# A change to a kernel

A Trainium2 kernel in Tile. Each change is traced through the code before it is run; then its result is given, and at the end why.

## The inputs

From the reference program:

~~~python
D_MODEL = 1024
BATCH = 1
SEQ = 256
DEPTH = 1
RWKV_HEAD_DIM = 64
RWKV_DIM = D_MODEL // 2
RWKV_HEADS = RWKV_DIM // RWKV_HEAD_DIM
DECAY_RANK = 64
ICLR_RANK = 64
GATE_RANK = 128
GN_EPS = 64e-5
ATTN_HEAD_DIM = 64
ATTN_DIM = D_MODEL // 2
ATTN_HEADS = ATTN_DIM // ATTN_HEAD_DIM
MOBA_BLOCK = 256
MOBA_TOPK = 3
Q_BLOCK = 128
ROPE_THETA = 500000.0
ROPE_DIM = ATTN_HEAD_DIM // 4
NEG_INF = -1e30
N_BRANCHES = 2
N_EXPERTS = 32
TOP_K = 4
D_EXPERT = D_MODEL
SWIGLU_LIMIT = 7.0
SWIGLU_ALPHA = 1.702
EXPERT_ROW_BLOCK = 128
DEEPNORM_ALPHA = (2.0 * DEPTH) ** 0.25
DEEPNORM_BETA = (8.0 * DEPTH) ** -0.25
LN_EPS = 1e-5
RWKV_COLS = 3 * RWKV_DIM + DECAY_RANK + ICLR_RANK + GATE_RANK
ATTN_COLS = 3 * ATTN_DIM
GATE_COLS = N_BRANCHES * D_MODEL
IN_COLS = RWKV_COLS + ATTN_COLS + GATE_COLS
RWKV_SPLITS = (RWKV_DIM, 2 * RWKV_DIM, 3 * RWKV_DIM, 3 * RWKV_DIM + DECAY_RANK, 3 * RWKV_DIM + DECAY_RANK + ICLR_RANK)
kernel_name = 'rwkv7_moba_gated_hybrid_moe_block'
~~~

The reference program's inputs, by name, type and shape:

~~~text
x: float32 [1, 256, 1024]
ln1_g: float32 [1, 1024]
ln1_b: float32 [1, 1024]
ln2_g: float32 [1, 1024]
ln2_b: float32 [1, 1024]
w_in: float32 [1, 1024, 5376]
shift_mix: float32 [1, 1792]
decay_w0: float32 [1, 512]
decay_up: float32 [1, 64, 512]
iclr_a0: float32 [1, 512]
iclr_up: float32 [1, 64, 512]
gate_up: float32 [1, 128, 512]
k_k: float32 [1, 512]
k_a: float32 [1, 512]
r_k: float32 [1, 8, 64]
gn_g: float32 [1, 512]
gn_b: float32 [1, 512]
w_branch_rwkv: float32 [1, 512, 1024]
w_branch_attn: float32 [1, 512, 1024]
w_out: float32 [1, 1024, 1024]
router_w: float32 [1, 1024, 32]
router_b: float32 [1, 32]
expert_w_in: float32 [1, 32, 1024, 2048]
expert_b_in: float32 [1, 32, 2048]
expert_w_out: float32 [1, 32, 1024, 1024]
expert_b_out: float32 [1, 32, 1024]
~~~

## The kernel

This version passes the check below. Parts that the changes do not touch are left out, as marked.

~~~python
from contextlib import ExitStack
import numpy as np
import concourse.bass as bass
import concourse.tile as tile
from concourse import mybir
from concourse._compat import with_exitstack
F32 = mybir.dt.float32
F32R = mybir.dt.float32r
BF16 = mybir.dt.bfloat16
I32 = mybir.dt.int32
U8 = mybir.dt.uint8
AF = mybir.ActivationFunctionType
ALU = mybir.AluOpType
PSUM = bass.MemoryType.PSUM
P = 128
T = 256
NB = T // P
D = 1024
KD = D // P
HD = 64
RW = 512
E = 32
F = 1024
CAP = 64
TOPK = 4
ALPHA = 2.0 ** 0.25
LN_EPS = 1e-5
GN_EPS = 64e-5
DECAY_C = float(np.exp(np.float64(-0.5)))
SENT = 3.0e38
SUB = 16
LEVELS = (16, 32, 64)
RW_COLS = 1792
ATT0 = RW_COLS
GATE0 = RW_COLS + 1536
RING_A = 3
RING_B = 5
RING_C = 7
RING_D = 4
C_ID, C_ONE, C_CEN, C_PERM, C_COS, C_SIN, C_CAUS, C_EYE, C_MQ, C_LEV, C_END = 0, 128, 256, 384, 512, 768, 1024, 1280, 1536, 1540, 1796
M_SC, M_LEV, M_END = 0, 256, 256 + 256 * len(LEVELS)
# ... lines 42 to 45 left out
    same = (p[:, None] // HD) == (p[None, :] // HD)
# ... lines 47 to 71 left out
def hybrid_block_kernel(ctx: ExitStack, tc: tile.TileContext, A, out, dbg=None):
    nc = tc.nc
    dbg = dbg or {}
    def L(name):
        return A[name][0]
    const = ctx.enter_context(tc.tile_pool(name="const", bufs=1))
    ring_a = ctx.enter_context(tc.tile_pool(name="ring_a", bufs=RING_A))
    ident = const.tile([P, P], F32, name="ident")
    one_row = const.tile([1, P], F32, name="one_row")
    nc.gpsimd.memset(one_row, 1.0)
    iota = const.tile([P, CAP], F32, name="iota")
    nc.gpsimd.iota(iota, pattern=[[1, CAP]], base=1, channel_multiplier=0, allow_small_or_imprecise_dtypes=True)
    mx = ExitStack()
    mixp = mx.enter_context(tc.tile_pool(name="mixp", bufs=1))
    cf = mixp.tile([P, C_LEV], F32, name="cf")
    cm = mixp.tile([P, M_END], U8, name="cm")
# ... lines 88 to 90 left out
    wsp = mx.enter_context(tc.tile_pool(name="wsp", bufs=2))
    px_ctx = ExitStack()
    pg = px_ctx.enter_context(tc.tile_pool(name="pg", bufs=2, space=PSUM))
    pw = px_ctx.enter_context(tc.tile_pool(name="pw", bufs=4, space=PSUM))
    pa = px_ctx.enter_context(tc.tile_pool(name="pa", bufs=2, space=PSUM))
    tmp_ctx = ExitStack()
    tp = tmp_ctx.enter_context(tc.tile_pool(name="tp", bufs=1, side="right"))
    tp2 = tmp_ctx.enter_context(tc.tile_pool(name="tp2", bufs=2, side="right"))
    def work():
        return pw.tile([P, 512], F32, name="w")
    def awork():
        return pa.tile([P, 512], F32, name="a")
    nc.scalar.dma_start(out=ident, in_=A["cf"][:, 0:P])
    x_sb = ring_a.tile([P, 2048], F32, name="ring").rearrange("p (b d) -> p b d", b=NB)
# ... lines 105 to 109 left out
    def halves(t, k):
        return t[0].rearrange("p (k c) -> p k c", k=k), t[1].rearrange("p (k c) -> p k c", k=k)
    def split(raw, n=2, pool=True):
        hi = wsp.tile([P, 2048], F32R, name="wh")
        lo = wsp.tile([P, 2048], F32R, name="wl")
        s = 2048 // n
        for i in range(n):
            sl = slice(i * s, (i + 1) * s)
            nc.scalar.copy(out=hi[:, sl], in_=raw[:, sl])
            eng = nc.gpsimd if pool and i % 2 else nc.vector
            eng.tensor_tensor(out=lo[:, sl], in0=raw[:, sl], in1=hi[:, sl].bitcast(F32), op=ALU.subtract)
        return hi, lo
    def load(view, k):
        raw = ring_a.tile([P, 2048], F32, name="ring")
        nc.sync.dma_start(out=raw.rearrange("p (k c) -> p k c", k=k), in_=view)
        return raw
    def chunk(view, k):
        return halves(split(load(view, k)), k)
    def col_chunk(col):
        return chunk(w_in[:, :, col:col + 256], KD)
# ... lines 130 to 132 left out
    rows = mixp.tile([nvec, P], F32, name="rows")
# ... lines 134 to 136 left out
        src = L(n)
# ... lines 138 to 144 left out
    ups = tp.tile([P, RW], F32, name="ups")
    nc.sync.dma_start(out=ups[0:64, :], in_=L("decay_up"))
    nc.sync.dma_start(out=ups[64:128, :], in_=L("iclr_up"))
    gup = tp.tile([P, RW], F32, name="gup")
    nc.sync.dma_start(out=gup, in_=L("gate_up"))
    nc.sync.dma_start(out=cf[:, P:C_LEV], in_=A["cf"][:, P:C_LEV])
    lev_t = tp.tile([P, 2 * P], F32, name="rope_s")
# ... lines 152 to 157 left out
    eps_g = const.tile([P, 1], F32, name="eps_g")
    nc.gpsimd.memset(eps_g, GN_EPS)
    eps_l = const.tile([P, 1], F32, name="eps_l")
    nc.gpsimd.memset(eps_l, LN_EPS)
    reset = tp.tile([P, 4, 129], F32, name="reset")
    nc.gpsimd.memset(reset, 1.0)
    nc.gpsimd.memset(reset[:, :, 0:1], 0.0)
    sc_t = tp.tile([P, 8, 512], F32, name="sc_t")
    nc.vector.memset(sc_t, 0.0)
    blk = tp.tile([P, SUB, 32], F32, name="blk")
    nc.vector.memset(blk, 0.0)
    sigw = tp.tile([P, 4, 129], F32, name="sigw")
    nc.gpsimd.memset(sigw[:, :, 0:1], 0.0)
    xh = mixp.tile([P, KD, T], F32R, name="xh")
    xl = mixp.tile([P, KD, T], F32R, name="xl")
    for k2 in range(KD // 2):
        ps = work()
# ... lines 175 to 178 left out
        sl = slice(2 * k2, 2 * k2 + 2)
        psv = ps.rearrange("p (k t) -> p k t", k=2)
        nc.scalar.copy(out=xh[:, sl, :], in_=psv)
        nc.vector.tensor_tensor(out=xl[:, sl, :], in0=psv, in1=xh[:, sl, :].bitcast(F32), op=ALU.subtract)
    vec = mixp.tile([P, nvec], F32, name="vec")
    ps = work()
    nc.tensor.transpose(out=ps[:, 0:nvec], in_=rows, identity=ident[0:nvec, 0:nvec])
    nc.vector.tensor_copy(out=vec, in_=ps[:, 0:nvec])
    omm = mixp.tile([P, 14], F32, name="omm")
    nc.vector.tensor_scalar(out=omm, in0=vec[:, 0:14], scalar1=-1.0, scalar2=1.0, op0=ALU.mult, op1=ALU.add)
    omka = mixp.tile([P, 4], F32, name="omka")
    nc.vector.tensor_scalar(out=omka, in0=vec[:, V_KA:V_KA + 4], scalar1=-1.0, scalar2=1.0, op0=ALU.mult, op1=ALU.add)
    def vc(base, i):
        return vec[:, base + i:base + i + 1]
    def three(ps, a, b, first, last, same_first=True):
        nc.tensor.matmul(ps, lhsT=a[0], rhs=b[0], start=first, stop=False)
        nc.tensor.matmul(ps, lhsT=a[0], rhs=b[1], start=False, stop=False)
        nc.tensor.matmul(ps, lhsT=a[1], rhs=b[0], start=False, stop=last)
    def gemm_cm(w):
        ps = pg.tile([P, 512], F32, name="g")
        for c in range(2):
            for k in range(KD):
                cs = slice(c * P, (c + 1) * P)
                three(ps[:, c * T:(c + 1) * T], (w[0][:, k, cs], w[1][:, k, cs]), (xh[:, k, :], xl[:, k, :]), k == 0, k == KD - 1)
        return ps
    def gemm_tm(w):
        ps = pg.tile([P, 512], F32, name="g")
        for b in range(NB):
            for k in range(KD):
                bs = slice(b * P, (b + 1) * P)
                three(ps[:, b * 256:(b + 1) * 256], (xh[:, k, bs], xl[:, k, bs]), (w[0][:, k, :], w[1][:, k, :]), k == 0, k == KD - 1)
        return ps
    def shifted(ps, col, dst):
        for c in range(2):
            ct = col // P + c
            pc = ps[:, c * T:(c + 1) * T]
            nc.scalar.activation(out=dst[:, c, :], in_=pc, func=AF.Copy, scale=omm[:, ct:ct + 1])
            nc.vector.scalar_tensor_tensor(out=dst[:, c, 1:T], in0=pc[:, 0:T - 1], scalar=vec[:, ct:ct + 1], in1=dst[:, c, 1:T], op0=ALU.mult, op1=ALU.add)
    ps = gemm_cm(halves(split(lora, 4, False), KD))
    lo_t = tp.tile([P, 2, T], F32, name="lo_t")
# ... lines 219 to 221 left out
    yr = [mixp.tile([P, 4, T], F32R, name=n) for n in ("yrh", "yrl")]
    ya = [mixp.tile([P, 4, T], F32R, name=n) for n in ("yah", "yal")]
    def rwkv_half(hf):
        def t4(name, pool=tp):
            return pool.tile([P, 512], F32, name=name)
        def v3(t):
            return t.rearrange("p (c t) -> p c t", c=2)
        def v4(t):
            return t.rearrange("p (c t) -> p c t", c=4)
# ... lines 231 to 243 left out
        nc.scalar.copy(out=g_t, in_=psgt)
# ... lines 245 to 249 left out
        cum = tp.tile([P, 4, 129], F32, name="cum")
        nc.vector.tensor_tensor_scan(out=cum.rearrange("p b t -> p (b t)"), data0=reset.rearrange("p b t -> p (b t)"), data1=sigw.rearrange("p b t -> p (b t)"), initial=0.0, op0=ALU.mult, op1=ALU.add)
        rel = tp.tile([P, 4, 129], F32, name="rel")
        nc.vector.tensor_tensor(out=rel, in0=cum, in1=cum[:, :, 64:65].to_broadcast([P, 4, 129]), op=ALU.subtract)
        fs = tp.tile([P, 2], F32, name="fs")
# ... lines 255 to 265 left out
        ps = work()
        nc.tensor.matmul(ps, lhsT=bones, rhs=sq, start=True, stop=True)
# ... lines 268 to 277 left out
        ar = tp.tile([P, 4, 2, P], F32, name="ar")
# ... lines 279 to 288 left out
        ps = work()
        nc.tensor.matmul(ps, lhsT=bones, rhs=prod, start=True, stop=True)
        nc.vector.tensor_tensor(out=bon, in0=ps, in1=v_t, op=ALU.mult)
        vt = tp.tile([P, 4, P], F32, name="er")
        ps = work()
        for i in range(4):
            nc.tensor.transpose(out=ps[:, i * P:(i + 1) * P], in_=v4(v_t)[:, i, :], identity=ident)
        nc.scalar.copy(out=vt, in_=v4(ps))
        bkt = tp.tile([P, 2, 2, P], F32, name="ek")
        ps = work()
        for q, src in enumerate((bt, kt)):
# ... lines 300 to 302 left out
        nc.scalar.copy(out=bkt.rearrange("p q c n -> p (q c n)"), in_=ps)
        y_t = t4("ea")
        def lev(i, tr):
            o = M_LEV + i * 256 + (P if tr else 0)
            return cm[:, None, o:o + P].to_broadcast([P, 4, P])
# ... lines 308 to 318 left out
        xt = tp.tile([P, 8, P], F32, name="xt")
        xm = tp.tile([P, 8, P], F32, name="xm")
# ... lines 321 to 327 left out
        rows_t = tp.tile([P, SUB, 2, SUB], F32, name="ea")
        nc.vector.transpose(out=rows_t.rearrange("p t q s -> p (t q s)"), in_=blk.rearrange("p t c -> p (t c)"))
        pair = tp.tile([P, 2, SUB, SUB], F32, name="rel")
        nn, pr = pair[:, 0], pair[:, 1]
        nc.vector.tensor_tensor(out=nn, in0=rows_t[:, :, 0, :], in1=rows_t[:, :, 1, :], op=ALU.add)
        xb = tp.tile([P, SUB, SUB], F32, name="xb")
# ... lines 334 to 339 left out
        back = tp.tile([P, SUB, 32], F32, name="cum")
        nc.vector.transpose(out=back.rearrange("p t c -> p (t c)"), in_=rows_t.rearrange("p t q s -> p (t q s)"))
        for i in range(4):
            rs = slice(32 * i, 32 * i + 32)
            nc.scalar.copy(out=xt[rs, :, rs].rearrange("p u (q t) -> p u q t", q=2), in_=back[rs, :, 0:16].rearrange("p t (u q) -> p u q t", q=2))
        for c in range(2):
            ps = work()
            for u in range(4):
                nc.tensor.transpose(out=ps[:, u * P:(u + 1) * P], in_=xt[:, 4 * c + u, :], identity=ident)
            nc.scalar.copy(out=xm[:, 4 * c:4 * c + 4, :], in_=v4(ps))
        for li in range(len(LEVELS)):
            zts = []
            for c in range(2):
                zt = tp2.tile([P, 4, P], F32, name="zt")
                pz = work()
                for u in range(4):
                    nc.tensor.matmul(pz[:, u * P:(u + 1) * P], lhsT=sc_t[:, 4 * c + u, 0:P], rhs=xm[:, 4 * c + u, :], start=True, stop=True)
                nc.scalar.copy(out=zt, in_=v4(pz))
                zts.append(zt)
            for c in range(2):
                zt = zts[c]
                us = slice(4 * c, 4 * c + 4)
                pxt = work()
                for u in range(4):
                    nc.tensor.matmul(pxt[:, u * P:(u + 1) * P], lhsT=zt[:, u, :], rhs=xt[:, 4 * c + u, :], start=True, stop=True)
                if li < len(LEVELS) - 1:
                    px = work()
                    for u in range(4):
                        nc.tensor.matmul(px[:, u * P:(u + 1) * P], lhsT=xt[:, 4 * c + u, :], rhs=zt[:, u, :], start=True, stop=True)
                    nc.vector.copy_predicated(out=xm[:, us, :], mask=lev(li, False), data=v4(px))
                nc.vector.copy_predicated(out=xt[:, us, :], mask=lev(li, True), data=v4(pxt))
        s0s = [None, None]
        for b in range(NB):
            wss = []
            for c in range(2):
                i = 2 * c + b
                sc, s0 = sc_t[:, 4 * c:4 * c + 4, :], s0s[c]
                w_s = tp2.tile([P, P], F32, name="w_s")
                ps0 = work()
                pws = (ps0, work() if b else ps0)
                for h in range(2):
                    u = b * 2 + h
                    hs = slice(h * HD, (h + 1) * HD)
                    if b:
                        nc.tensor.matmul(pws[h][:, hs], lhsT=ar[hs, i, 0, :], rhs=s0[hs, :], start=True, stop=False)
                    nc.tensor.matmul(pws[h][:, hs], lhsT=sc[:, u, 256:384], rhs=vt[:, i, hs], start=not b, stop=True)
                    if b:
                        nc.scalar.copy(out=w_s[:, hs], in_=pws[h][:, hs])
                if not b:
                    nc.scalar.copy(out=w_s, in_=ps0[:, 0:P])
                wss.append(w_s)
            uss = []
            for c in range(2):
                u_s = tp2.tile([P, P], F32, name="u_s")
                ps = work()
                for h in range(2):
                    u = b * 2 + h
                    hs = slice(h * HD, (h + 1) * HD)
                    nc.tensor.matmul(ps[:, hs], lhsT=xt[:, 4 * c + u, :], rhs=wss[c][:, hs], start=True, stop=True)
                nc.scalar.copy(out=u_s, in_=ps[:, 0:P])
                uss.append(u_s)
            for c in range(2):
                i = 2 * c + b
                sc, u_s = sc_t[:, 4 * c:4 * c + 4, :], uss[c]
                if b == 0:
                    s0 = tp2.tile([P, HD], F32, name="s0")
                    ps = work()
                    for h in range(2):
                        hs = slice(h * HD, (h + 1) * HD)
                        nc.tensor.matmul(ps[hs, 0:HD], lhsT=bkt[:, 1, c, hs], rhs=vt[:, i, hs], start=True, stop=False)
                        nc.tensor.matmul(ps[hs, 0:HD], lhsT=bkt[:, 0, c, hs], rhs=u_s[:, hs], start=False, stop=True)
                    nc.vector.tensor_scalar(out=s0, in0=ps[:, 0:HD], scalar1=fs[:, c:c + 1], scalar2=None, op0=ALU.mult)
                    s0s[c] = s0
                s0 = s0s[c]
                ps = work()
                for h in range(2):
                    u = b * 2 + h
                    hs = slice(h * HD, (h + 1) * HD)
                    nc.tensor.matmul(ps[hs, 0:P], lhsT=vt[:, i, hs], rhs=sc[:, u, 384:512], start=True, stop=False)
                    if b:
                        nc.tensor.matmul(ps[hs, 0:P], lhsT=s0[hs, :], rhs=ar[hs, i, 1, :], start=False, stop=False)
                    nc.tensor.matmul(ps[hs, 0:P], lhsT=u_s[:, hs], rhs=sc[:, u, 128:256], start=False, stop=True)
                nc.scalar.copy(out=v4(y_t)[:, i, :], in_=ps[:, 0:P])
        psc, psv = work(), work()
        nc.tensor.matmul(psc, lhsT=centre, rhs=y_t, start=True, stop=True)
# ... lines 425 to 432 left out
        for c in range(2):
            j = 2 * hf + c
            cs = slice(c * T, (c + 1) * T)
            nc.scalar.activation(out=yn[:, cs], in_=yn[:, cs], func=AF.Identity, scale=vc(V_GG, j), bias=vc(V_GB, j))
        nc.vector.tensor_tensor(out=yn, in0=yn, in1=bon, op=ALU.add)
        nc.vector.tensor_tensor(out=yn, in0=yn, in1=g_t, op=ALU.mult)
        js = slice(2 * hf, 2 * hf + 2)
        nc.scalar.copy(out=yr[0][:, js, :], in_=v3(yn))
        nc.vector.tensor_tensor(out=yr[1][:, js, :], in0=v3(yn), in1=yr[0][:, js, :].bitcast(F32), op=ALU.subtract)
    def attention_half(hf):
        def rope(col, scale, name):
            ps = gemm_cm(col_chunk(col))
            s = tp.tile([P, 512], F32, name="rope_s")
            nc.scalar.activation(out=s, in_=ps, func=AF.Copy, scale=scale)
            pp = awork()
            nc.tensor.matmul(pp, lhsT=perm, rhs=s, start=True, stop=True)
            o = tp.tile([P, 2, T], F32, name=name)
            t2 = tp.tile([P, 2, T], F32, name="rope_t")
            nc.vector.tensor_tensor(out=o, in0=s.rearrange("p (c t) -> p c t", c=2), in1=cf[:, None, C_COS:C_COS + T].to_broadcast([P, 2, T]), op=ALU.mult)
            nc.vector.tensor_tensor(out=t2, in0=pp.rearrange("p (c t) -> p c t", c=2), in1=cf[:, None, C_SIN:C_SIN + T].to_broadcast([P, 2, T]), op=ALU.mult)
            nc.vector.tensor_tensor(out=o, in0=o, in1=t2, op=ALU.add)
            return o
        q = rope(ATT0 + hf * 256, 0.125, "aq")
        k = rope(ATT0 + 512 + hf * 256, 1.0, "ak")
        ps = gemm_tm(col_chunk(ATT0 + 1024 + hf * 256))
        va = tp.tile([P, NB, 256], F32, name="va")
        nc.scalar.copy(out=va, in_=ps.rearrange("p (b c) -> p b c", b=NB))
        for c in range(2):
            po = awork()
            for h in range(2):
# ... lines 463 to 466 left out
                sm = tp2.tile([P, 384], F32, name="sm", bufs=3)
                st = tp2.tile([P, 6], F32, name="st")
                nc.vector.tensor_tensor_reduce(out=sm[:, 0:P], in0=ps[:, 0:P], in1=cf[:, C_CAUS + P:C_CAUS + 2 * P], scale=1.0, scalar=-SENT, op0=ALU.add, op1=ALU.max, accum_out=st[:, 0:1])
                nc.vector.tensor_tensor_reduce(out=sm[:, P:384], in0=ps[:, P:384], in1=cf[:, C_CAUS:C_CAUS + 2 * P], scale=1.0, scalar=-SENT, op0=ALU.add, op1=ALU.max, accum_out=st[:, 1:2])
                nc.vector.tensor_scalar(out=st[:, 0:2], in0=st[:, 0:2], scalar1=-1.0, scalar2=None, op0=ALU.mult)
                nc.scalar.activation(out=sm[:, 0:P], in_=sm[:, 0:P], func=AF.Exp, bias=st[:, 0:1], accum_out=st[:, 2:3])
                nc.scalar.activation(out=sm[:, P:384], in_=sm[:, P:384], func=AF.Exp, bias=st[:, 1:2], accum_out=st[:, 3:4])
                nc.vector.reciprocal(out=st[:, 4:6], in_=st[:, 2:4])
                nc.vector.tensor_scalar(out=sm[:, 0:P], in0=sm[:, 0:P], scalar1=st[:, 4:5], scalar2=None, op0=ALU.mult)
                nc.vector.tensor_scalar(out=sm[:, P:384], in0=sm[:, P:384], scalar1=st[:, 5:6], scalar2=None, op0=ALU.mult)
                ps = awork()
                for i in range(3):
                    nc.tensor.transpose(out=ps[:, i * P:(i + 1) * P], in_=sm[:, i * P:(i + 1) * P], identity=ident)
                pt = tp2.tile([P, 384], F32, name="sm", bufs=3)
                nc.scalar.copy(out=pt, in_=ps[:, 0:384])
                vs = slice(c * P + h * HD, c * P + (h + 1) * HD)
                nc.tensor.matmul(po[hs, 0:P], lhsT=va[:, 0, vs], rhs=pt[:, 0:P], start=True, stop=True)
                nc.tensor.matmul(po[hs, P:T], lhsT=va[:, 0, vs], rhs=pt[:, P:2 * P], start=True, stop=False)
                nc.tensor.matmul(po[hs, P:T], lhsT=va[:, 1, vs], rhs=pt[:, 2 * P:384], start=False, stop=True)
            j = 2 * hf + c
            nc.scalar.copy(out=ya[0][:, j, :], in_=po[:, 0:T])
            nc.vector.tensor_tensor(out=ya[1][:, j, :], in0=po[:, 0:T], in1=ya[0][:, j, :].bitcast(F32), op=ALU.subtract)
    gates = mixp.tile([P, 16, T], F32, name="gates")
    def gate_chunk(i):
        ps = gemm_cm(col_chunk(GATE0 + i * 256))
        nc.scalar.activation(out=gates[:, 2 * i:2 * i + 2, :], in_=ps.rearrange("p (c t) -> p c t", c=2), func=AF.Sigmoid)
# ... lines 493 to 499 left out
    pers = ctx.enter_context(tc.tile_pool(name="pers", bufs=1, side="right"))
    ring_b = ctx.enter_context(tc.tile_pool(name="ring_b", bufs=RING_B, side="right"))
    if "yr" in dbg:
        for n, t in (("yr", yr), ("ya", ya)):
            s = ring_a.tile([P, 2048], F32, name="ring")[:, 0:1024].rearrange("p (j t) -> p j t", j=4)
            nc.vector.tensor_tensor(out=s, in0=t[0].bitcast(F32), in1=t[1].bitcast(F32), op=ALU.add)
            nc.sync.dma_start(out=dbg[n].rearrange("(j p) t -> p j t", p=P), in_=s)
        nc.sync.dma_start(out=dbg["gates"].rearrange("(j p) t -> p j t", p=P), in_=gates)
    late_ctx = ExitStack()
    late = late_ctx.enter_context(tc.tile_pool(name="late", bufs=2, side="right"))
    late1 = late_ctx.enter_context(tc.tile_pool(name="late1", bufs=1, side="right"))
    x1 = pers.tile([P, NB, D], F32, name="x1")
    r1 = pers.tile([P, NB, E], F32, name="r1")
    wt = pers.tile([P, NB, E], F32, name="wt")
    mk = pers.tile([P, NB, E], BF16, name="mk")
    cnt = pers.tile([1, 2], F32, name="cnt")
    cnt_i = pers.tile([1, 1], I32, name="cnt_i")
    tri = late1.tile([P, P], BF16, name="tri")
    nc.gpsimd.tensor_copy(out=tri, in_=cm[:, M_SC:M_SC + P])
    ones = late1.tile([P, P], BF16, name="ones")
    nc.gpsimd.memset(ones, 1.0)
    sel = pers.tile([3 * E, E], BF16, name="sel")
    for i in range(3):
        nc.vector.tensor_copy(out=sel[i * E:(i + 1) * E, :], in_=ident[0:E, 0:E])
    wbr = L("w_branch_rwkv").rearrange("(k p) c -> p k c", p=P)
    wba = L("w_branch_attn").rearrange("(k p) c -> p k c", p=P)
    mh = late1.tile([P, KD, T], F32R, name="mh")
    ml = late1.tile([P, KD, T], F32R, name="ml")
    for half in range(2):
        hs = slice(half * 512, (half + 1) * 512)
        wr = chunk(wbr[:, :, hs], 4)
        wa = chunk(wba[:, :, hs], 4)
        for dt in range(4):
            ds = slice(dt * P, (dt + 1) * P)
            di = half * 4 + dt
            ps = pg.tile([P, 512], F32, name="g")
            for q, (w, y) in enumerate(((wr, yr), (wa, ya))):
                for k in range(4):
                    three(ps[:, q * T:(q + 1) * T], (w[0][:, k, ds], w[1][:, k, ds]), (y[0][:, k, :], y[1][:, k, :]), k == 0, k == 3)
            m = late.tile([P, 2, T], F32, name="m")
            nc.vector.tensor_tensor(out=m, in0=ps.rearrange("p (q t) -> p q t", q=2), in1=gates[:, di::8, :], op=ALU.mult)
            nc.vector.tensor_tensor(out=m[:, 0, :], in0=m[:, 0, :], in1=m[:, 1, :], op=ALU.add)
            nc.scalar.copy(out=mh[:, di, :], in_=m[:, 0, :])
            nc.vector.tensor_tensor(out=ml[:, di, :], in0=m[:, 0, :], in1=mh[:, di, :].bitcast(F32), op=ALU.subtract)
    nc.sync.dma_start(out=x1, in_=x_in)
    g1 = late1.tile([P, D], F32, name="g1")
    b1 = late1.tile([P, D], F32, name="b1")
    nc.sync.dma_start(out=g1, in_=L("ln1_g").partition_broadcast(P))
    nc.sync.dma_start(out=b1, in_=L("ln1_b").partition_broadcast(P))
    rw = late1.tile([P, KD, E], F32, name="rw")
    nc.sync.dma_start(out=rw, in_=L("router_w").rearrange("(k p) e -> p k e", p=P))
    rb = late1.tile([P, E], F32, name="rb")
    nc.sync.dma_start(out=rb, in_=L("router_b").partition_broadcast(P))
    bp = pers.tile([3 * E, 2 * F], BF16, name="bp")
    bin_ = ring_b.tile([P, 2048], F32, name="ring")[0:E, :]
    nc.sync.dma_start(out=bin_, in_=L("expert_b_in"))
    wo = L("w_out").rearrange("(k p) c -> p k c", p=P)
    pacc = [[work() for _ in range(2)] for _ in range(NB)]
    def out_gemm(q, w, b):
        bs = slice(b * P, (b + 1) * P)
        for kk in range(2):
            k = 2 * q + kk
            for h in range(2):
                hs = slice(h * 512, (h + 1) * 512)
                three(pacc[b][h], (mh[:, k, bs], ml[:, k, bs]), (w[0][:, kk, hs], w[1][:, kk, hs]), k == 0, k == KD - 1)
# ... lines 565 to 569 left out
    for i in range(3):
        nc.scalar.copy(out=bp[i * E:(i + 1) * E, :], in_=bin_)
        if i < 2:
            nc.vector.tensor_tensor(out=bin_, in0=bin_, in1=bp[i * E:(i + 1) * E, :], op=ALU.subtract)
    for b in range(NB):
        for h in range(2):
            hs = slice(h * 512, (h + 1) * 512)
            nc.vector.scalar_tensor_tensor(out=x1[:, b, hs], in0=x1[:, b, hs], scalar=ALPHA, in1=pacc[b][h], op0=ALU.mult, op1=ALU.add)
    if "z" in dbg:
        nc.sync.dma_start(out=dbg["z"].rearrange("(b p) d -> p b d", p=P), in_=x1)
    mx.close()
    def layer_norm(z, g, b, dst, small):
        st = small.tile([P, 2, 6], F32, name="ln_st")
        mv = small.tile([P, 2], F32, name="ln_mv")
# ... lines 584 to 586 left out
        rs = small.tile([P, 1], F32, name="ln_rs")
        nc.scalar.activation(out=rs, in_=mv[:, 1:2], func=AF.Sqrt, bias=eps_l)
        nc.vector.reciprocal(out=rs, in_=rs)
        for h in range(2):
            hs = slice(h * 512, (h + 1) * 512)
            nc.vector.scalar_tensor_tensor(out=dst[:, hs], in0=z[:, hs], scalar=mv[:, 0:1], in1=g[:, hs], op0=ALU.subtract, op1=ALU.mult)
            nc.vector.scalar_tensor_tensor(out=dst[:, hs], in0=dst[:, hs], scalar=rs, in1=b[:, hs], op0=ALU.mult, op1=ALU.add)
    for b in range(NB):
        layer_norm(x1[:, b, :], g1, b1, x1[:, b, :], late)
        x1t = late.tile([P, KD, P], F32, name="x1t")
        for h in range(2):
            ps = work()
            for i in range(4):
                k = 4 * h + i
                nc.tensor.transpose(out=ps[:, i * P:(i + 1) * P], in_=x1[:, b, k * P:(k + 1) * P], identity=ident)
            nc.scalar.copy(out=x1t[:, 4 * h:4 * h + 4, :], in_=ps.rearrange("p (k t) -> p k t", k=4))
        ps = work()
        for k in range(KD):
            nc.tensor.matmul(ps[:, 0:E], lhsT=x1t[:, k, :], rhs=rw[:, k, :], start=k == 0, stop=k == KD - 1)
        lg = late.tile([P, E + 4], F32, name="lg")
        nc.vector.memset(lg[:, E:E + 4], SENT)
        nc.vector.tensor_tensor(out=lg[:, 0:E], in0=ps[:, 0:E], in1=rb, op=ALU.add)
        top = late.tile([P, 8], F32, name="top")
        nc.vector.max(out=top, in_=lg[:, 0:E])
        nc.vector.memset(top[:, TOPK:8], SENT)
        mr = late.tile([P, E + 4], F32, name="mr")
        nc.vector.match_replace(out=mr, in_to_replace=top, in_values=lg, imm_value=-SENT)
        msk = late.tile([P, E], F32, name="msk")
        nc.vector.tensor_tensor(out=msk, in0=mr[:, 0:E], in1=lg[:, 0:E], op=ALU.not_equal)
        nc.vector.tensor_copy(out=mk[:, b, :], in_=msk)
        nm = late.tile([P, 2], F32, name="nm")
        nc.vector.tensor_scalar(out=nm[:, 0:1], in0=top[:, 0:1], scalar1=-1.0, scalar2=None, op0=ALU.mult)
        nc.scalar.activation(out=mr[:, 0:E], in_=lg[:, 0:E], func=AF.Exp, bias=nm[:, 0:1])
        nc.vector.scalar_tensor_tensor(out=mr[:, 0:E], in0=mr[:, 0:E], scalar=1.0, in1=msk, op0=ALU.mult, op1=ALU.mult, accum_out=nm[:, 1:2])
        nc.vector.reciprocal(out=nm[:, 1:2], in_=nm[:, 1:2])
        nc.vector.tensor_scalar(out=wt[:, b, :], in0=mr[:, 0:E], scalar1=nm[:, 1:2], scalar2=None, op0=ALU.mult)
        ps = work()
        if b:
            nc.tensor.matmul(ps[:, 0:E], lhsT=ones, rhs=mk[:, 0, :], start=True, stop=False)
        nc.tensor.matmul(ps[:, 0:E], lhsT=tri, rhs=mk[:, b, :], start=not b, stop=True)
        nc.vector.scalar_tensor_tensor(out=r1[:, b, :], in0=ps[:, 0:E], scalar=1.0, in1=msk, op0=ALU.add, op1=ALU.mult)
    ps = work()
    for b in range(NB):
# ... lines 630 to 634 left out
    moe = ctx.enter_context(tc.tile_pool(name="moe", bufs=1))
    m2 = ctx.enter_context(tc.tile_pool(name="m2", bufs=2))
    ring_c = ctx.enter_context(tc.tile_pool(name="ring_c", bufs=RING_C))
    ring_d = ctx.enter_context(tc.tile_pool(name="ring_d", bufs=RING_D, side="right"))
    ph = ctx.enter_context(tc.tile_pool(name="ph", bufs=2, space=PSUM))
    py = ctx.enter_context(tc.tile_pool(name="py", bufs=1, space=PSUM))
    pt_ = ctx.enter_context(tc.tile_pool(name="pt", bufs=3, space=PSUM))
    def mwork():
        return pt_.tile([P, 512], F32, name="t")
    bo = ring_d.tile([P, 2048], F32, name="ring")[0:E, 0:D]
    nc.gpsimd.dma_start(out=bo, in_=L("expert_b_out"))
    acc = moe.tile([P, NB, D], F32, name="acc")
    def residual():
        wtt = moe.tile([E, NB, P], F32, name="wtt")
        ps = mwork()
        for b in range(NB):
            nc.tensor.transpose(out=ps[0:E, b * P:(b + 1) * P], in_=wt[:, b, :], identity=ident)
        nc.vector.tensor_copy(out=wtt, in_=ps[0:E, 0:T].rearrange("e (b t) -> e b t", b=NB))
        for b in range(NB):
            for h in range(2):
                hs = slice(h * 512, (h + 1) * 512)
                ps = mwork()
                nc.tensor.matmul(ps, lhsT=wtt[:, b, :], rhs=bo[:, hs], start=True, stop=True)
                nc.vector.scalar_tensor_tensor(out=acc[:, b, hs], in0=x1[:, b, hs], scalar=ALPHA, in1=ps, op0=ALU.mult, op1=ALU.add)
    ewi = L("expert_w_in").rearrange("e (k p) c -> e p k c", p=P)
    ewo = L("expert_w_out").rearrange("e (k p) c -> e p k c", p=P)
    slots = [ring_a] * RING_A + [ring_b] * RING_B + [ring_c] * RING_C + [ring_d] * RING_D
    nxt = [0]
    def stream(view):
        pool = slots[nxt[0] % len(slots)]
        nxt[0] += 1
        t = pool.tile([P, 2048], F32, name="ring")
        nc.sync.dma_start(out=t if len(view.shape) == 2 else t.rearrange("p (k c) -> p k c", k=view.shape[1]), in_=view)
        return t
    def one_hot(r, w, n, tag):
        oh = moe.tile([P, NB, n * CAP], F32, name="oh" + tag)
        ohw = moe.tile([P, NB, n * CAP], F32, name="ohw" + tag)
        for b in range(NB):
            o3 = oh[:, b, :].rearrange("p (e s) -> p e s", e=n)
            w3 = ohw[:, b, :].rearrange("p (e s) -> p e s", e=n)
            nc.vector.tensor_tensor(out=o3, in0=r[:, b, :][:, :, None].to_broadcast([P, n, CAP]), in1=iota[:, None, :].to_broadcast([P, n, CAP]), op=ALU.is_equal)
            nc.vector.tensor_tensor(out=w3, in0=o3, in1=w[:, b, :][:, :, None].to_broadcast([P, n, CAP]), op=ALU.mult)
        return oh, ohw
    def gather(oh, n, tag):
        ns = n * CAP
        xg = m2.tile([P, KD, ns], F32, name="xg" + tag)
        per = 512 // ns
        for k0 in range(0, KD, per):
            ps = mwork()
            for i in range(per):
                k = k0 + i
                for b in range(NB):
                    nc.tensor.matmul(ps[:, i * ns:(i + 1) * ns], lhsT=x1[:, b, k * P:(k + 1) * P], rhs=oh[:, b, :], start=b == 0, stop=b == NB - 1)
            nc.scalar.copy(out=xg[:, k0:k0 + per, :], in_=ps.rearrange("p (k s) -> p k s", k=per))
        return xg
    def scatter_weights(ohw, n, tag):
        ns = n * CAP
        ct = moe.tile([P, NB, P], F32, name="ct" + tag)
        ps = mwork()
        for b in range(NB):
            nc.tensor.transpose(out=ps[0:ns, b * P:(b + 1) * P], in_=ohw[:, b, :], identity=ident)
        nc.vector.tensor_copy(out=ct[0:ns], in_=ps[0:ns, 0:T].rearrange("s (b t) -> s b t", b=NB))
        return ct
    def swiglu(xg, sl, wi, sel_e):
        h = ph.tile([P, 2, 512], F32, name="h")
        se = m2.tile([3 * E, CAP], BF16, name="se")
        nc.vector.tensor_copy(out=se, in_=sel_e.to_broadcast([3 * E, CAP]))
        for q in range(2):
            for half in range(2):
                c0 = q * F + half * 512
                nc.tensor.matmul(h[half * CAP:(half + 1) * CAP, q, :], lhsT=se, rhs=bp[:, c0:c0 + 512], start=True, stop=False)
        for k in range(KD):
            for q in range(2):
                for half in range(2):
                    c0 = q * F + half * 512
                    nc.tensor.matmul(h[half * CAP:(half + 1) * CAP, q, :], lhsT=xg[:, k, sl], rhs=wi[k][:, c0:c0 + 512], start=False, stop=k == KD - 1)
        gm = moe.tile([P, 512], F32, name="gm")
        lc = moe.tile([P, 512], F32, name="lc")
        nc.vector.tensor_scalar(out=gm, in0=h[:, 0, :], scalar1=7.0, scalar2=None, op0=ALU.min)
        nc.scalar.activation(out=h[:, 0, :], in_=gm, func=AF.Sigmoid, scale=1.702)
        nc.vector.tensor_scalar(out=lc, in0=h[:, 1, :], scalar1=7.0, scalar2=-7.0, op0=ALU.min, op1=ALU.max)
        nc.vector.scalar_tensor_tensor(out=lc, in0=lc, scalar=1.0, in1=gm, op0=ALU.add, op1=ALU.mult)
        nc.vector.tensor_tensor(out=lc, in0=lc, in1=h[:, 0, :], op=ALU.mult)
        ps = mwork()
        for i in range(4):
            nc.tensor.transpose(out=ps[:, i * P:(i + 1) * P], in_=lc[:, i * P:(i + 1) * P], identity=ident)
        at = m2.tile([P, 4, 2, CAP], F32, name="at")
        nc.scalar.copy(out=at.rearrange("p i h s -> p (i h s)"), in_=ps)
        return at
    def down(at, wo_, yp, r0_):
        y = py.tile([P, 512], F32, name="y")
        for kf in range(KD):
            for dh in range(2):
                nc.tensor.matmul(y[dh * CAP:(dh + 1) * CAP, :], lhsT=at[:, kf % 4, kf // 4, :], rhs=wo_[kf // 2][:, (kf % 2) * D + dh * 512:(kf % 2) * D + (dh + 1) * 512], start=kf == 0, stop=kf == KD - 1)
        for dh in range(2):
            nc.scalar.copy(out=yp[r0_:r0_ + CAP, dh * 512:(dh + 1) * 512], in_=y[dh * CAP:(dh + 1) * CAP, :])
    def combine(ct, yp, ns):
        for b in range(NB):
            for h in range(2):
                hs = slice(h * 512, (h + 1) * 512)
                ps = mwork()
                nc.tensor.matmul(ps, lhsT=ct[0:ns, b, :], rhs=yp[0:ns, hs], start=True, stop=True)
                nc.vector.tensor_tensor(out=acc[:, b, hs], in0=acc[:, b, hs], in1=ps, op=ALU.add)
    def overflow():
        most = nc.values_load(cnt_i[0:1, 0:1], min_val=0, max_val=T, skip_runtime_bounds_check_because="a count of T tokens")
        with tc.If(most > CAP):
            with tc.For_i(0, E, 1) as ev:
                rc = m2.tile([P, NB, 1], F32, name="rc")
                wc = m2.tile([P, NB, 1], F32, name="wc")
                sc_ = m2.tile([3 * E, 1], BF16, name="sc_")
                nc.vector.tensor_copy(out=rc, in_=r1[:, :, bass.ds(ev, 1)])
                nc.vector.tensor_copy(out=wc, in_=wt[:, :, bass.ds(ev, 1)])
                nc.vector.tensor_copy(out=sc_, in_=sel[:, bass.ds(ev, 1)])
                for blk in range(1, T // CAP):
                    wi = [stream(ewi[bass.ds(ev, 1), :, k, :].rearrange("e p c -> (e p) c")) for k in range(KD)]
                    wo_ = [stream(ewo[bass.ds(ev, 1), :, 2 * q:2 * q + 2, :].rearrange("e p k c -> (e p) k c")) for q in range(4)]
                    nc.vector.tensor_scalar(out=rc, in0=rc, scalar1=-float(CAP), scalar2=None, op0=ALU.add)
                    oh, ohw = one_hot(rc, wc, 1, "")
                    xg = gather(oh, 1, "")
                    ct = scatter_weights(ohw, 1, "")
                    at = swiglu(xg, slice(0, CAP), wi, sc_)
                    yp = moe.tile([P, D], F32, name="yp")
                    down(at, wo_, yp, 0)
                    combine(ct, yp, CAP)
    def down_half(at, wo_, dh, yp, r0_):
        y = mwork()
        for kf in range(KD):
            for q in range(2):
                c0 = (kf % 4) * 512 + q * 256
                nc.tensor.matmul(y[q * CAP:(q + 1) * CAP, 0:256], lhsT=at[:, kf % 4, kf // 4, :], rhs=wo_[kf // 4][:, c0:c0 + 256], start=kf == 0, stop=kf == KD - 1)
        for q in range(2):
            dst = yp[r0_:r0_ + CAP, dh * 512 + q * 256:dh * 512 + (q + 1) * 256]
            src = y[q * CAP:(q + 1) * CAP, 0:256]
            if q:
                nc.vector.tensor_copy(out=dst, in_=src)
            else:
                nc.scalar.copy(out=dst, in_=src)
    for e in range(E):
        i = e % 2
        last = e == E - 1
        if e == E - 2:
            overflow()
            gb2 = slots[0].tile([P, 2048], F32, name="ring")
            nc.sync.dma_start(out=gb2[0:1, 0:D], in_=A["ln2_g"])
            nc.sync.dma_start(out=gb2[0:1, D:2 * D], in_=A["ln2_b"])
            for q in range(4):
                ps = mwork()
                nc.tensor.matmul(ps, lhsT=one_row, rhs=gb2[0:1, q * 512:(q + 1) * 512], start=True, stop=True)
                nc.scalar.copy(out=gb2[:, q * 512:(q + 1) * 512], in_=ps)
        if i == 0:
            es = slice(e, e + 2)
            oh, ohw = one_hot(r1[:, :, es], wt[:, :, es], 2, "")
            xg = gather(oh, 2, "")
        wi = [stream(ewi[e, :, k, :]) for k in range(KD)]
        if last:
            wo_ = [stream(ewo[e, :, 4 * q:4 * q + 4, dh * 512:(dh + 1) * 512]) for dh in range(2) for q in range(2)]
        else:
            wo_ = [stream(ewo[e, :, 2 * q:2 * q + 2, :]) for q in range(4)]
        at = swiglu(xg, slice(i * CAP, (i + 1) * CAP), wi, sel[:, e:e + 1])
        if i == 0:
            ct = scatter_weights(ohw, 2, "")
            yp = moe.tile([P, D], F32, name="yp")
        if e == 0:
            residual()
        if last:
            break
        down(at, wo_, yp, i * CAP)
        if i:
            combine(ct, yp, P)
    o_v = out.rearrange("(b p) d -> p b d", p=P)
    zs, sts = [], []
    for b in range(NB):
        st = m2.tile([P, 2, 6], F32, name="ln_st")
        sts.append(st)
    for h in range(2):
        hs = slice(h * 512, (h + 1) * 512)
        z = ph.tile([P, 2, 512], F32, name="h")
        zs.append(z)
        for b in range(NB):
            nc.tensor.matmul(z[:, b, :], lhsT=ident, rhs=acc[:, b, hs], start=True, stop=False)
        down_half(at, wo_[2 * h:2 * h + 2], h, yp, CAP)
        for b in range(NB):
            nc.tensor.matmul(z[:, b, :], lhsT=ct[:, b, :], rhs=yp[:, hs], start=False, stop=True)
            nc.vector.bn_stats(out=sts[b][:, h, :], in_=z[:, b, :])
    for b in range(NB):
        mv = m2.tile([P, 2], F32, name="ln_mv")
        rs = m2.tile([P, 2], F32, name="ln_rs")
        nc.vector.bn_aggr(out=mv, in_=sts[b])
        nc.scalar.activation(out=rs[:, 0:1], in_=mv[:, 1:2], func=AF.Sqrt, bias=eps_l)
        nc.vector.reciprocal(out=rs[:, 0:1], in_=rs[:, 0:1])
        nc.vector.tensor_scalar(out=rs[:, 1:2], in0=mv[:, 0:1], scalar1=rs[:, 0:1], scalar2=-1.0, op0=ALU.mult, op1=ALU.mult)
        for h in range(2):
            hs = slice(h * 512, (h + 1) * 512)
            o = acc[:, b, hs]
            nc.scalar.activation(out=o, in_=zs[h][:, b, :], func=AF.Identity, scale=rs[:, 0:1], bias=rs[:, 1:2])
            nc.vector.tensor_tensor(out=o, in0=o, in1=gb2[:, hs], op=ALU.mult)
            eng = nc.gpsimd if h == 0 else nc.vector
            eng.tensor_tensor(out=o, in0=o, in1=gb2[:, D + h * 512:D + (h + 1) * 512], op=ALU.add)
            (nc.sync if h == 0 else nc.scalar).dma_start(out=o_v[:, b, hs], in_=o)
_INS = ['x', 'ln1_g', 'ln1_b', 'ln2_g', 'ln2_b', 'w_in', 'shift_mix', 'decay_w0', 'decay_up', 'iclr_a0', 'iclr_up',
        'gate_up', 'k_k', 'k_a', 'r_k', 'gn_g', 'gn_b', 'w_branch_rwkv', 'w_branch_attn', 'w_out',
        'router_w', 'router_b', 'expert_w_in', 'expert_b_in', 'expert_w_out', 'expert_b_out']
def kernel(**inputs):
    import concourse.bacc as _bacc
    from concourse.bass_utils import run_bass_kernel_spmd as _run
    nc = _bacc.Bacc("TRN2", target_bir_lowering=False, num_devices=1)
    arrays, A = {}, {}
    def give(name, a):
        arrays[f"in_{name}_dram"] = a
        A[name] = nc.dram_tensor(f"in_{name}_dram", a.shape, mybir.dt.from_np(a.dtype), kind="ExternalInput").ap()
# ... lines 845 to 847 left out
    out = nc.dram_tensor("out_0_dram", (T, D), F32, kind="ExternalOutput").ap()
    with tile.TileContext(nc) as tc:
        hybrid_block_kernel(tc, A, out)
    r = _run(nc, [arrays], core_ids=[0])
    return r.results[0]["out_0_dram"].reshape(1, T, D)
~~~

## The check

Each version is built for the chip and then run in the instruction-level simulator with its race detector on. The run must end, and the outputs must be finite and agree with the reference within bounds. A version can fail by a data race, a semaphore race, a deadlock, NaN or inf, wrong values, a read of memory that it has not written, or a refusal by the build. The simulator fills memory that was never written with NaN and refuses most reads of bytes that still belong to an earlier tile. Tile gives a tile its slot at its first write; tiles of one tag take their slots in the order in which the code first writes them, while other ready work may be reordered; a deadlock over slots is found when the kernel is built.

## Change 1, to the kernel above

~~~diff
--- before.py
+++ after.py
@@ -641,9 +641,8 @@
     pt_ = ctx.enter_context(tc.tile_pool(name="pt", bufs=3, space=PSUM))
     def mwork():
         return pt_.tile([P, 512], F32, name="t")
-    bo = ring_d.tile([P, 2048], F32, name="ring")[0:E, 0:D]
-    nc.gpsimd.dma_start(out=bo, in_=L("expert_b_out"))
     acc = moe.tile([P, NB, D], F32, name="acc")
+    nc.gpsimd.memset(acc, 0.0)
     def residual():
         wtt = moe.tile([E, NB, P], F32, name="wtt")
         ps = mwork()
@@ -654,18 +653,26 @@
             for h in range(2):
                 hs = slice(h * 512, (h + 1) * 512)
                 ps = mwork()
-                nc.tensor.matmul(ps, lhsT=wtt[:, b, :], rhs=bo[:, hs], start=True, stop=True)
-                nc.vector.scalar_tensor_tensor(out=acc[:, b, hs], in0=x1[:, b, hs], scalar=ALPHA, in1=ps, op0=ALU.mult, op1=ALU.add)
+                nc.tensor.matmul(ps, lhsT=wtt[:, b, :], rhs=bo[h], start=True, stop=True)
+                nc.vector.scalar_tensor_tensor(out=acc[:, b, hs], in0=x1[:, b, hs], scalar=ALPHA, in1=acc[:, b, hs], op0=ALU.mult, op1=ALU.add)
+                nc.vector.tensor_tensor(out=acc[:, b, hs], in0=acc[:, b, hs], in1=ps, op=ALU.add)
     ewi = L("expert_w_in").rearrange("e (k p) c -> e p k c", p=P)
     ewo = L("expert_w_out").rearrange("e (k p) c -> e p k c", p=P)
     slots = [ring_a] * RING_A + [ring_b] * RING_B + [ring_c] * RING_C + [ring_d] * RING_D
-    nxt = [0]
-    def stream(view):
-        pool = slots[nxt[0] % len(slots)]
-        nxt[0] += 1
-        t = pool.tile([P, 2048], F32, name="ring")
-        nc.sync.dma_start(out=t if len(view.shape) == 2 else t.rearrange("p (k c) -> p k c", k=view.shape[1]), in_=view)
-        return t
+    views = []
+    for e in range(E):
+        views += [ewi[e, :, k, :] for k in range(KD)]
+        if e < E - 1:
+            views += [ewo[e, :, 2 * q:2 * q + 2, :] for q in range(4)]
+        else:
+            views += [ewo[e, :, 4 * q:4 * q + 4, dh * 512:(dh + 1) * 512] for dh in range(2) for q in range(2)]
+    tiles = []
+    def stream(n):
+        for i in range(len(tiles), n):
+            t = slots[i % len(slots)].tile([P, 2048], F32, name="ring")
+            v = views[i]
+            nc.sync.dma_start(out=t if len(v.shape) == 2 else t.rearrange("p (k c) -> p k c", k=v.shape[1]), in_=v)
+            tiles.append(t)
     def one_hot(r, w, n, tag):
         oh = moe.tile([P, NB, n * CAP], F32, name="oh" + tag)
         ohw = moe.tile([P, NB, n * CAP], F32, name="ohw" + tag)
@@ -695,7 +702,7 @@
             nc.tensor.transpose(out=ps[0:ns, b * P:(b + 1) * P], in_=ohw[:, b, :], identity=ident)
         nc.vector.tensor_copy(out=ct[0:ns], in_=ps[0:ns, 0:T].rearrange("s (b t) -> s b t", b=NB))
         return ct
-    def swiglu(xg, sl, wi, sel_e):
+    def swiglu(xg, sl, wi, sel_e, between=None):
         h = ph.tile([P, 2, 512], F32, name="h")
         se = m2.tile([3 * E, CAP], BF16, name="se")
         nc.vector.tensor_copy(out=se, in_=sel_e.to_broadcast([3 * E, CAP]))
@@ -707,7 +714,9 @@
             for q in range(2):
                 for half in range(2):
                     c0 = q * F + half * 512
-                    nc.tensor.matmul(h[half * CAP:(half + 1) * CAP, q, :], lhsT=xg[:, k, sl], rhs=wi[k][:, c0:c0 + 512], start=False, stop=k == KD - 1)
+                    nc.tensor.matmul(h[half * CAP:(half + 1) * CAP, q, :], lhsT=xg[:, k, sl], rhs=wi(k, c0), start=False, stop=k == KD - 1)
+        if between:
+            between()
         gm = moe.tile([P, 512], F32, name="gm")
         lc = moe.tile([P, 512], F32, name="lc")
         nc.vector.tensor_scalar(out=gm, in0=h[:, 0, :], scalar1=7.0, scalar2=None, op0=ALU.min)
@@ -725,7 +734,7 @@
         y = py.tile([P, 512], F32, name="y")
         for kf in range(KD):
             for dh in range(2):
-                nc.tensor.matmul(y[dh * CAP:(dh + 1) * CAP, :], lhsT=at[:, kf % 4, kf // 4, :], rhs=wo_[kf // 2][:, (kf % 2) * D + dh * 512:(kf % 2) * D + (dh + 1) * 512], start=kf == 0, stop=kf == KD - 1)
+                nc.tensor.matmul(y[dh * CAP:(dh + 1) * CAP, :], lhsT=at[:, kf % 4, kf // 4, :], rhs=wo_(kf, dh), start=kf == 0, stop=kf == KD - 1)
         for dh in range(2):
             nc.scalar.copy(out=yp[r0_:r0_ + CAP, dh * 512:(dh + 1) * 512], in_=y[dh * CAP:(dh + 1) * CAP, :])
     def combine(ct, yp, ns):
@@ -739,22 +748,24 @@
         most = nc.values_load(cnt_i[0:1, 0:1], min_val=0, max_val=T, skip_runtime_bounds_check_because="a count of T tokens")
         with tc.If(most > CAP):
             with tc.For_i(0, E, 1) as ev:
-                rc = m2.tile([P, NB, 1], F32, name="rc")
-                wc = m2.tile([P, NB, 1], F32, name="wc")
-                sc_ = m2.tile([3 * E, 1], BF16, name="sc_")
+                rc = moe.tile([P, NB, 1], F32, name="rc")
+                wc = moe.tile([P, NB, 1], F32, name="wc")
+                sc_ = moe.tile([3 * E, 1], BF16, name="sc_")
                 nc.vector.tensor_copy(out=rc, in_=r1[:, :, bass.ds(ev, 1)])
                 nc.vector.tensor_copy(out=wc, in_=wt[:, :, bass.ds(ev, 1)])
                 nc.vector.tensor_copy(out=sc_, in_=sel[:, bass.ds(ev, 1)])
+                def piece(src, k, c0):
+                    t = m2.tile([P, 512], F32, name="piece")
+                    nc.sync.dma_start(out=t, in_=src[bass.ds(ev, 1), :, k, c0:c0 + 512].rearrange("e p c -> (e p) c"))
+                    return t
                 for blk in range(1, T // CAP):
-                    wi = [stream(ewi[bass.ds(ev, 1), :, k, :].rearrange("e p c -> (e p) c")) for k in range(KD)]
-                    wo_ = [stream(ewo[bass.ds(ev, 1), :, 2 * q:2 * q + 2, :].rearrange("e p k c -> (e p) k c")) for q in range(4)]
                     nc.vector.tensor_scalar(out=rc, in0=rc, scalar1=-float(CAP), scalar2=None, op0=ALU.add)
                     oh, ohw = one_hot(rc, wc, 1, "")
                     xg = gather(oh, 1, "")
                     ct = scatter_weights(ohw, 1, "")
-                    at = swiglu(xg, slice(0, CAP), wi, sc_)
+                    at = swiglu(xg, slice(0, CAP), lambda k, c0: piece(ewi, k, c0), sc_)
                     yp = moe.tile([P, D], F32, name="yp")
-                    down(at, wo_, yp, 0)
+                    down(at, lambda kf, dh: piece(ewo, kf, dh * 512), yp, 0)
                     combine(ct, yp, CAP)
     def down_half(at, wo_, dh, yp, r0_):
         y = mwork()
@@ -769,38 +780,39 @@
                 nc.vector.tensor_copy(out=dst, in_=src)
             else:
                 nc.scalar.copy(out=dst, in_=src)
+    def chunks(e):
+        stream((e + 1) * 12)
+        c = tiles[e * 12:(e + 1) * 12]
+        return (lambda k, c0: c[k][:, c0:c0 + 512]), (lambda kf, dh: c[8 + kf // 2][:, (kf % 2) * D + dh * 512:(kf % 2) * D + (dh + 1) * 512]), c[8:]
+    stream(len(slots))
+    overflow()
+    bo = [moe.tile([P, 512], F32, name=n)[0:E, :] for n in ("gm", "lc")]
+    for h in range(2):
+        nc.gpsimd.dma_start(out=bo[h], in_=L("expert_b_out")[:, h * 512:(h + 1) * 512])
     for e in range(E):
         i = e % 2
         last = e == E - 1
-        if e == E - 2:
-            overflow()
-            gb2 = slots[0].tile([P, 2048], F32, name="ring")
-            nc.sync.dma_start(out=gb2[0:1, 0:D], in_=A["ln2_g"])
-            nc.sync.dma_start(out=gb2[0:1, D:2 * D], in_=A["ln2_b"])
-            for q in range(4):
-                ps = mwork()
-                nc.tensor.matmul(ps, lhsT=one_row, rhs=gb2[0:1, q * 512:(q + 1) * 512], start=True, stop=True)
-                nc.scalar.copy(out=gb2[:, q * 512:(q + 1) * 512], in_=ps)
         if i == 0:
             es = slice(e, e + 2)
             oh, ohw = one_hot(r1[:, :, es], wt[:, :, es], 2, "")
             xg = gather(oh, 2, "")
-        wi = [stream(ewi[e, :, k, :]) for k in range(KD)]
-        if last:
-            wo_ = [stream(ewo[e, :, 4 * q:4 * q + 4, dh * 512:(dh + 1) * 512]) for dh in range(2) for q in range(2)]
-        else:
-            wo_ = [stream(ewo[e, :, 2 * q:2 * q + 2, :]) for q in range(4)]
-        at = swiglu(xg, slice(i * CAP, (i + 1) * CAP), wi, sel[:, e:e + 1])
+        wi, wo_, wo_c = chunks(e)
+        at = swiglu(xg, slice(i * CAP, (i + 1) * CAP), wi, sel[:, e:e + 1], residual if e == 0 else None)
         if i == 0:
             ct = scatter_weights(ohw, 2, "")
             yp = moe.tile([P, D], F32, name="yp")
-        if e == 0:
-            residual()
         if last:
             break
         down(at, wo_, yp, i * CAP)
         if i:
             combine(ct, yp, P)
+    gb2 = x1.rearrange("p b d -> p (b d)")
+    nc.sync.dma_start(out=gb2[0:1, 0:D], in_=A["ln2_g"])
+    nc.sync.dma_start(out=gb2[0:1, D:2 * D], in_=A["ln2_b"])
+    for q in range(4):
+        ps = mwork()
+        nc.tensor.matmul(ps, lhsT=one_row, rhs=gb2[0:1, q * 512:(q + 1) * 512], start=True, stop=True)
+        nc.scalar.copy(out=gb2[:, q * 512:(q + 1) * 512], in_=ps)
     o_v = out.rearrange("(b p) d -> p b d", p=P)
     zs, sts = [], []
     for b in range(NB):
@@ -812,7 +824,7 @@
         zs.append(z)
         for b in range(NB):
             nc.tensor.matmul(z[:, b, :], lhsT=ident, rhs=acc[:, b, hs], start=True, stop=False)
-        down_half(at, wo_[2 * h:2 * h + 2], h, yp, CAP)
+        down_half(at, wo_c[2 * h:2 * h + 2], h, yp, CAP)
         for b in range(NB):
             nc.tensor.matmul(z[:, b, :], lhsT=ct[:, b, :], rhs=yp[:, hs], start=False, stop=True)
             nc.vector.bn_stats(out=sts[b][:, h, :], in_=z[:, b, :])
~~~

### Trace

1. Hunks in order.
   - `bo` leaves `ring_d`, and `acc` gets a GpSimd memset to 0.
   - `residual` reads `bo[h]` and adds in two Vector steps.
   - `stream(n)` works from a list `views` and a list `tiles`.
   - `swiglu` takes a callable `wi` and a hook `between`; `down` takes a callable `wo_`.
   - `overflow` moves `rc`, `wc`, `sc_` to `moe` and loads `piece` tiles of [P, 512] from `m2`.
   - `chunks(e)` is new. 19 chunks are streamed, then `overflow()` runs before all experts, and `bo` takes tags `gm` and `lc`.
   - `gb2` becomes a view of `x1`, filled after the expert loop. `down_half` reads `wo_c`.

2. Algebra of `acc`. Before, `residual` set ALPHA·x1 + bias, and every `combine` added to it. Now the memset gives 0, `overflow` may add S, and `residual` computes ALPHA·x1 + S and then adds `ps`. Does any `combine` come before the memset? The first is inside `overflow()`, later in program order on the same tile, so the tile dependency orders GpSimd's write before Vector's read. If the branch is skipped, `in1=acc` reads zeros, never unwritten bytes. The sum is the same apart from rounding order.

3. Operands of `residual`. The `scalar_tensor_tensor` has two SBUF inputs, `x1` and `acc`, both starting at partition 0. The `tensor_tensor` has one SBUF and one PSUM input. GpSimd's memset is in SBUF. The matmul has `wtt[:, b, :]` on 32 partitions against `bo[h]` of [32, 512], whose output is one 2 KiB bank. All are legal.

4. Who writes `bo`? `moe.tile([P, 512], F32, name=n)[0:E, :]` for "gm" and "lc" is written by `nc.gpsimd.dma_start(out=bo[h], ...[:, h * 512:(h + 1) * 512])`. That is 32 rows of 512 floats, columns 0..511 and 512..1023, which match the old `bo[:, hs]`. The closure finds `bo` because it is bound before the first `residual` call.

5. Could the `gm`/`lc` slots (bufs=1) lock up or be overwritten too soon?
   - First writes of tag `gm` run: the overflow tiles inside the If, then `bo[0]`, then expert 0's `gm`.
   - In expert 0, `if between: between()` stands before `gm = moe.tile(...)`, so all four reads of `bo` come before the next tile of the tag.
   - `residual` needs `wtt`, `mwork` banks and `acc`; none of them depends on the new `gm`.
   - Its four accumulating results and the transpose take turns in three `t` banks, each freed by Vector. `scatter_weights` requests its bank after them.
   No cycle appears.

6. Ring slots. `len(slots)` = 3+5+7+4 = 19. `stream(19)` makes tiles 0..18, one per slot.
   - e=0: target 12, nothing new; c = tiles[0:12].
   - e=1: target 24; tiles 19..23 go to indices 0..4, namely three of `ring_a` and two of `ring_b`. Their old holders are tiles 0..4, `wi` of expert 0, whose readers are already written. c = tiles[12:24].
   - e=15: target 192; tiles 180..191 replace 161..172, and 168..179 belong to expert 14. All readers of the replaced ones precede.
   - e=31: target 384 = 32·12; `views` has 384 entries.
   Slot demand never waits on a reader later in the code. The old `bo` no longer holds a `ring_d` slot.

7. Indexing of the chunks. For `wi`, `c[k][:, c0:c0 + 512]` is unchanged. For `wo_`, `c[8 + kf // 2]` with the offset (kf%2)·D + dh·512 equals the old expression; kf=7 gives c[11], columns 1024+dh·512. The last expert's views run dh outer and q inner, so `wo_c[2h:2h+2]` are the two row groups of half h, as `down_half` expects.

8. Overflow pieces. `piece(ewi, k, c0)` loads row block k, columns c0..c0+511, with c0 = 0, 512, 1024, 1536. `piece(ewo, kf, dh * 512)` loads row block kf with the same columns as before. Per block there are 32 pieces for `swiglu` and 16 for `down`. Each is read by exactly one matmul before the piece two later reuses its slot, so bufs=2 suffices. The single `rc` slot holds one tile per trip, decremented for blk=1, 2, 3. Its readers are in the same trip, and the back edge is a full barrier.

9. Can the 19 prefetches in flight across the If and loop upset semaphores? Their tiles are not touched inside. The loop's back edge drains and passes barriers before a semaphore reset, and Tile generates all waits, with no manual one in the diff. The printed code gives no increment outside that scheme. How the library settles outstanding DMAs at loop entry is not printed; this remains the residual risk.

10. Tags first used inside a conditional: `oh`, `ct`, `yp` and others now get their first tile there. Each later tile has its own writer outside the If, so a skipped branch leaves no reader without data. `ct[0:ns]` is written for 64 rows and read for 64 rows in overflow, and for 128 in pairs.

11. SBUF bytes per partition.
    - Rings: 19·8192 = 155648.
    - `const` about 1344; `pers` about 13056.
    - `moe`: 8192+1024+2048+1024+4096+4096 = 20480, plus about 96 for `rc`, `wc`, `sc_`.
    - `m2`: 8192+256+4096+256 = 12800, plus 4096 for `piece`.
    The total is about 207520 against 212992, leaving about 5.3 KiB. PSUM is still 4+1+3 = 8 banks.

12. `gb2` over `x1`. The last reads of `x1` are the `gather` for es = 30..31; `residual` read it at e=0. The two ln2 DMAs into row 0 come after them in program order and overlap tracked bytes, so they wait. NB·D = 2048 floats covers both vectors. Each copy to `gb2[:, q*512:...]` follows the matmul that read row 0 of the same columns. After that, only the final multiply and add read it, over all 128 written rows.

13. Lines 630 to 634 are left out and, by position, write the counts; `cnt_i` is read in `overflow` later than them in both versions. Moving that read earlier does not pass any printed writer of `cnt_i`, `r1`, `wt` or `sel`.

14. Weighing. The riskiest new access is `bo` in the `gm`/`lc` slots, closed by `if between: between()` ahead of the new tiles. Next is the prefetch across the dynamic loop, left to Tile's own synchronisation. Space, indices, values and slot order hold, so the forecast is a pass.

Verdict before the run: it passes the check (chance of passing: 84 in 100).

### Result

The version passed the check.

## Why change 1 passed

A near version deadlocked:

~~~text
DeadlockException: Deadlock detected!
Tile ring_3836 (needed by I-3837, InstDMACopy from kernel.py::677) is waiting for a slot of tag 'ring' (without tag= or offset=, a tile's tag is its name) of pool 'ring_b' (bufs=5); all of that tag's slots are held by ring_3010, ring_3012, ring_3014, ring_3016, ring_3018.
Tile ring_3830 (needed by I-3831, InstDMACopy from kernel.py::677) is waiting for a slot of tag 'ring' (without tag= or offset=, a tile's tag is its name) of pool 'ring_a' (bufs=3); all of that tag's slots are held by ring_3004, ring_3006, ring_3008.
[cut]
~~~

From that version to this one:

~~~diff
--- before.py
+++ after.py
@@ -642,7 +642,4 @@
     def mwork():
         return pt_.tile([P, 512], F32, name="t")
-    bo = [moe.tile([P, 512], F32, name=n)[0:E, :] for n in ("gm", "lc")]
-    for h in range(2):
-        nc.gpsimd.dma_start(out=bo[h], in_=L("expert_b_out")[:, h * 512:(h + 1) * 512])
     acc = moe.tile([P, NB, D], F32, name="acc")
     nc.gpsimd.memset(acc, 0.0)
@@ -790,4 +787,7 @@
     stream(len(slots))
     overflow()
+    bo = [moe.tile([P, 512], F32, name=n)[0:E, :] for n in ("gm", "lc")]
+    for h in range(2):
+        nc.gpsimd.dma_start(out=bo[h], in_=L("expert_b_out")[:, h * 512:(h + 1) * 512])
     for e in range(E):
         i = e % 2
~~~

The place that could most easily break is the pair of one-slot tags `gm` and `lc` in `moe`, which `bo` shares with `swiglu`. `overflow()` calls `swiglu` too, and that writes its own `gm` and `lc`. In this version `overflow()` stands before `bo = [moe.tile([P, 512], F32, name=n)[0:E, :] for n in ("gm", "lc")]`, so the overflow tiles come and go first. `bo` then takes the slots, `between()` runs `residual`, its last reader, and only then does expert 0 ask for `gm`.

The near version differs only in filling `bo` before `overflow()`. There the overflow's `gm` must wait for a slot whose holder is read by `residual`, and `residual` is written after `overflow()`. The tiles of tag `t` that `residual` needs come after the overflow's in the order of first writes, so the wait closes on itself. The message names only the consequence: a `ring_a` and a `ring_b` tile wait while all three and all five slots are held by earlier tiles, whose readers in the expert loop are likely stuck behind the overflow block. The printed part of the message does not name `gm` or `lc`; the two moved hunks tie them to it. The rule, tiles of one tag first written in code order, comes from the check's description.

On a chip. No chip run of this version is shown, and a pass in the simulator leaves that open.

The trace in hindsight. The forecast was right. Step 5 decided it: it lists overflow tiles, then `bo`, then expert 0's `gm`, and finds all reads of `bo` before the next tile. It does not say that the order of `overflow()` and `bo` is itself the protection. Step 11's "`const` about 1344" holds for the printed tiles: ident 512, one_row 512, iota 256 and two eps tiles of 4 bytes, which padding to 32 bytes each brings from 1288 to 1344; the total stays under the limit. Step 9 left prefetches across the dynamic loop as a doubt, which rested on unprinted library behaviour; the run speaks only for the simulator and only for the paths that it executed, and nothing shown says that the loop under the If ran. Step 13 rested on left-out lines.

To carry over. When a tile borrows a one-slot tag, check every user of that tag, including a helper called inside a conditional block: if the borrower's last reader depends on work behind the next tile of the tag, it must be written before that tile's first write.
